# A change to a kernel

A Trainium2 kernel in raw Bass. Each change is traced through the code before it is run; then its result is given, and at the end why.

## The inputs

From the reference program:

~~~python
D_MODEL = 1024
BATCH = 1
SEQ = 256
DEPTH = 2
CHUNK = 64
N_META = 16
NORM_EPS = 1e-6
HEAD_DIM = 64
MIX_WIDTH = D_MODEL
ATTN_HEADS = MIX_WIDTH // 2 // HEAD_DIM
KV_HEADS = ATTN_HEADS // 4
Q_PER_KV = ATTN_HEADS // KV_HEADS
ATTN_Q = ATTN_HEADS * HEAD_DIM
ATTN_KV = KV_HEADS * HEAD_DIM
ATTN_COLS = ATTN_Q + 2 * ATTN_KV
WINDOW = 128
WINDOW_CHUNKS = WINDOW // CHUNK
RWKV_HEADS = MIX_WIDTH // 4 // HEAD_DIM
RWKV_W = RWKV_HEADS * HEAD_DIM
W_RANK = 64
A_RANK = 64
G_RANK = 128
RWKV_COLS = 3 * RWKV_W + W_RANK + A_RANK + G_RANK
GN_EPS = 64e-5
CONV_CH = MIX_WIDTH - ATTN_Q - RWKV_W
CONV_K = 31
CONV_COLS = 2 * CONV_CH
IN_COLS = ATTN_COLS + RWKV_COLS + CONV_COLS
PEER_HEADS = 8
N_KEYS = 128
N_EXPERTS = N_KEYS * N_KEYS
PEER_TOPK = 16
PEER_QDIM = 256
PEER_HALF = PEER_QDIM // 2
PEER_BLOCK = 256
kernel_name = "hymba_rwkv7_conformer_swa_peer_trunk"
_drawn_inputs = setup_inputs
def setup_inputs(seed: int = 0) -> dict:
    key = jax.random.key(seed)
    ks = iter(jax.random.split(key, 40))
    nrm = lambda shape, scale: jax.random.normal(next(ks), shape, jnp.float32) * scale
    return {
        "x": nrm((BATCH, SEQ, D_MODEL), 1.0),
        "meta": nrm((N_META, D_MODEL), 1.0),
        "norm1_g": 1.0 + nrm((DEPTH, D_MODEL), 0.02),
        "w_in": nrm((DEPTH, D_MODEL, IN_COLS), D_MODEL ** -0.5),
        "q_norm_g": 1.0 + nrm((DEPTH, HEAD_DIM), 0.02),
        "k_norm_g": 1.0 + nrm((DEPTH, HEAD_DIM), 0.02),
        "attn_sinks": nrm((DEPTH, ATTN_HEADS), 0.5),
        "rwkv_mu": 0.5 + nrm((DEPTH, RWKV_COLS), 0.2),
        "rwkv_w0": -1.0 + nrm((DEPTH, RWKV_W), 0.5),
        "rwkv_w_lora": nrm((DEPTH, W_RANK, RWKV_W), 0.1),
        "rwkv_a0": nrm((DEPTH, RWKV_W), 0.1),
        "rwkv_a_lora": nrm((DEPTH, A_RANK, RWKV_W), 0.5 * A_RANK ** -0.5),
        "rwkv_g_lora": nrm((DEPTH, G_RANK, RWKV_W), G_RANK ** -0.5),
        "rwkv_k_k": 0.85 + nrm((DEPTH, RWKV_W), 0.05),
        "rwkv_k_a": 1.0 + nrm((DEPTH, RWKV_W), 0.05),
        "rwkv_r_k": nrm((DEPTH, RWKV_HEADS, HEAD_DIM), 0.1),
        "rwkv_gn_g": 1.0 + nrm((DEPTH, RWKV_W), 0.02),
        "rwkv_gn_b": nrm((DEPTH, RWKV_W), 0.02),
        "conv_w": nrm((DEPTH, CONV_K, CONV_CH), CONV_K ** -0.5),
        "conv_b": nrm((DEPTH, CONV_CH), 0.02),
        "conv_ln_g": 1.0 + nrm((DEPTH, CONV_CH), 0.02),
        "conv_ln_b": nrm((DEPTH, CONV_CH), 0.02),
        "w_out": nrm((DEPTH, MIX_WIDTH, D_MODEL), 0.5 * MIX_WIDTH ** -0.5),
        "norm2_g": 1.0 + nrm((DEPTH, D_MODEL), 0.02),
        "peer_wq": nrm((DEPTH, D_MODEL, PEER_HEADS * PEER_QDIM), D_MODEL ** -0.5),
        "peer_keys": nrm((DEPTH, PEER_HEADS, 2, N_KEYS, PEER_HALF), PEER_HALF ** -0.5),
        "peer_u": nrm((DEPTH, N_EXPERTS, D_MODEL), D_MODEL ** -0.5),
        "peer_v": nrm((DEPTH, N_EXPERTS, D_MODEL), PEER_HEADS ** -0.5),
    }
def setup_inputs(seed=0):
    import zlib
    import numpy as np
    out = dict(_drawn_inputs(seed))
    spreads = {}
    factors = {'q_norm_g': 3.131,
     'k_norm_g': 3.554,
     'rwkv_k_k': 21.988,
     'rwkv_gn_b': 2.805,
     'conv_ln_b': 2.776,
     'attn_sinks': 64.0}
    for name, (base, spread) in spreads.items():
        noise = np.random.default_rng([zlib.crc32(name.encode()), seed]).standard_normal(out[name].shape)
        drawn = base * np.exp(spread * noise) if base else spread * noise
        out[name] = __import__('jax').numpy.asarray(drawn.astype(out[name].dtype))
    for name, factor in factors.items():
        out[name] = (out[name] * factor).astype(out[name].dtype)
    return out
~~~

## The kernel

This version passes the check below. Parts that the changes do not touch are left out, as marked.

~~~python
from contextlib import ExitStack
import numpy as np
import concourse.bass as bass
from concourse import mybir
ALU = mybir.AluOpType
ACT = mybir.ActivationFunctionType
AX = mybir.AxisListType
F32 = mybir.dt.float32
F32R = mybir.dt.float32r
U32 = mybir.dt.uint32
P = 128
D = 1024
DC = D // P
SEQ = 256
NMETA = 16
T = SEQ + NMETA
DEPTH = 2
# ... lines 18 to 20 left out
CHUNK = 64
# ... lines 22 to 26 left out
NOUT = D // P
NCH = -(-T // CHUNK)
PAD = NCH * CHUNK - T
TP = NCH * CHUNK
LEVELS = (1, 2, 4, 8, 16, 32)
# ... lines 32 to 38 left out
TILES = ((0, NMETA), (NMETA, P), (NMETA + P, P))
NT = len(TILES)
NEG = -3.0e38
FAR = 1.0e30
VEC = dict(norm1=(0, 8), norm2=(8, 8), qg=(16, 1), kg=(17, 1), mu=(18, 8), w0=(26, 2), a0=(28, 2), k_k=(30, 2),
           k_a=(32, 2), r_k=(34, 2), gn_g=(36, 2), gn_b=(38, 2), conv_b=(40, 2), ln_g=(42, 2), ln_b=(44, 2),
           conv_w=(46, 2 * CONV_K), sink=(46 + 2 * CONV_K, AH))
NVEC = 46 + 2 * CONV_K + AH
RES = dict(ident=(0, P), ones=(P, P), iota=(2 * P, P), norm_eps=(3 * P, 1), gn_eps=(3 * P + 1, 1), fold=(3 * P + 2, 32))
NRES = 3 * P + 34
# ... lines 49 to 55 stand in the diff
NH = 4
UN = 12
AHEAD = 3
NPROJ = NZ + NOUT + NQ
NU0 = NPROJ
NV0 = NU0 + NKEYS
NW = NV0 + NKEYS
NP = NV0 + AHEAD
# ... lines 64 to 78 left out
class Layer:
    def __init__(self, l):
        self.last = l == DEPTH - 1
        self.t0 = NMETA if self.last else 0
# ... lines 83 to 105 left out
PACKED = TILES[0]
SCN = [[1 if x == PACKED else 4 for x in L.tiles] for L in LAYERS]
SC0 = [sum(sum(SCN[m]) for m in range(l)) for l in range(DEPTH)]
A0 = [sum(2 * len(LAYERS[m].tiles) for m in range(l)) for l in range(DEPTH + 1)]
KEYS_OF = (NMETA, 144, 208)
V_TILES = (("z", 0, P, (0, 0)), ("z", P, 16, (0, 1)), ("vcat", 0, P, (1, 0)), ("vcat", P, 80, (1, 1)))
Q2_AT = [(1, 0, 0, T), (2, 0, 0, T), (7, 0, 0, T), (0, 0, 0, T), (1, T, 0, 512 - T), (2, T, 512 - T, 2 * T - 512)]
# ... lines 113 to 119 stand in the diff
def constants():
    res = np.zeros((P, NRES), np.float32)
    res[:, 0:P] = np.eye(P)
    res[:, P:2 * P] = 1.0
    res[:, 2 * P:3 * P] = np.arange(P)[None]
    res[:, 3 * P] = NORM_EPS
    res[:, 3 * P + 1] = GN_EPS
    res[:, 3 * P + 2:] = np.arange(P)[:, None] % 32 == np.arange(32)[None]
    mix = np.zeros((P, NMIX), np.float32)
    def put(name, a):
        a = np.asarray(a, np.float32)
        mix[:a.shape[0], MIX[name][0]:MIX[name][0] + MIX[name][1]] = a.reshape(a.shape[0], -1)
    p = np.arange(P)
    put("blk", p[:, None] // HD == p[None] // HD)
    s, t = np.arange(CHUNK)[:, None], np.arange(CHUNK)[None]
    both = lambda a: np.concatenate([a, a], 0)
    put("mask4", both(np.stack([s < t, s <= t, s < t, s <= t], 1)))
    put("id2", both(s == t))
    cross = lambda b, r, c: (r // (2 * b) == c // (2 * b)) & ((r // b) % 2 == 1) & ((c // b) % 2 == 0)
# ... lines 139 to 144 stand in the diff
        k = np.asarray(keys)[None]
        qc, kc = (q - NMETA) // CHUNK, (k - NMETA) // CHUNK
        ok = (k < NMETA) | ((kc <= qc) & (kc >= qc - 1))
        return np.where(ok, np.abs(q - k), FAR)
    put("distA", dist(NMETA, range(0, 144)))
    put("distB", dist(NMETA + P, list(range(16)) + list(range(80, 272))))
    return res, mix
class Link:
    def __init__(self, eng, sem):
        self.eng, self.sem, self.n = eng, sem, 0
# ... lines 155 to 168 left out
def bc(ap, axis, n):
# ... lines 170 to 172 left out
    return a.broadcast_to(shape)
def trunk(nc, h0, vec, res_c, mix_c, lora_c, keys_c, w_c, u_c, v_c, ur_c, out):
    with ExitStack() as ctx:
        def sb(name, cols, dt=F32, parts=P):
            return ctx.enter_context(nc.sbuf_tensor(name, [parts, cols], dt))
        def twice(raw, low, cols):
            with nc.sbuf_tensor(raw, [P, cols], F32) as a:
                pass
            return a, sb(low, cols, F32R)
        def sem(name):
            return ctx.enter_context(nc.semaphore(name))
        h_t = sb("h", DC * T)
        xh_t = sb("x_hi", DC * T, F32R)
        xn_t, xl_t = twice("x", "x_lo", DC * T)
        res_t = sb("res", NRES)
        vec_t = sb("vecs", DEPTH * NVEC)
        whi_t = sb("w_hi", NH * D, F32R)
        wraw_t, wlo_t = twice("w", "w_lo", NL * D)
# ... lines 191 to 197 stand in the diff
        tok = lambda t: t[:, :].rearrange("p (c t) -> p c t", c=DC)
        xn, xh, xl = tok(xn_t), tok(xh_t), tok(xl_t)
        vecs = vec_t[:, :].rearrange("p (l n) -> p l n", l=DEPTH)
        ring = lambda t: t[:, :].rearrange("p (s k c) -> p s k c", k=DC, c=P)
        whi, wlo = ring(whi_t), ring(wlo_t)
        sel = sel_t[:, :].rearrange("p (s t) -> p s t", s=3)
        ohB = ohB_t[:, :].rearrange("p (b t n) -> p b t n", b=2, t=OHT)
# ... lines 205 to 218 left out
        def res(name):
            a, n = RES[name]
            return res_t[:, a:a + n]
        ident, ones, iota, fold = res("ident"), res("ones"), res("iota"), res("fold")
        def vcol(l, name, i=0, parts=slice(0, P)):
            a = VEC[name][0] + i
            return vecs[parts, l, a:a + 1]
        A = Arena(arena_t)
        mix_m = A.take(NMIX)
        lora = A.take(4 * P).rearrange("p (s n) -> p s n", s=2)
        sq = A.take(DC * T).rearrange("p (c t) -> p c t", c=DC)
# ... lines 230 to 239 left out
        alrh = A.take(4 * TP).rearrange("p (m j t) -> p m j t", m=2, j=2)
        al, rh = alrh[:, 0], alrh[:, 1]
        be_ka = A.take(4 * TP)
        be, ka = (be_ka[:, i * 2 * TP:(i + 1) * 2 * TP].rearrange("p (j t) -> p j t", j=2) for i in range(2))
        dall = two(TP)
        yT = two(TP)
        t1, t2, t3 = two(), two(), two(TP)
# ... lines 247 to 251 left out
        lw, cum = two(TP), two(TP)
        aa = two()
        dinv, dexc = two(TP), two(TP)
# ... lines 255 to 257 left out
        gram = A.take(NCH * 2 * 4 * CHUNK).rearrange("p (c j m t) -> p c j m t", c=NCH, j=2, m=4)
        cm = A.take(2 * TP).rearrange("p (j c t) -> p j c t", j=2, c=NCH)
# ... lines 260 to 271 left out
        qn = sq[:, 0:5, :]
# ... lines 273 to 292 left out
        gsum = A.take(PH)
        sc = A.take(NT * NQ * P).rearrange("p (s m n) -> p s m n", s=NT, m=NQ)
        assert A.at <= ARENA - 2 * D
        topi_u = topi.bitcast(U32).rearrange("p (h s k) -> p h s k", h=PH, s=2)
        fi_u = fi.bitcast(U32)
        fa_u = fa.bitcast(U32)
        def mix(name, parts=P):
            a, n = MIX[name]
# ... lines 301 to 309 stand in the diff
        s_w = [sem(f"weights_loaded_{i}") for i in range(NL)]
        s_hi = sem("weights_high_ready")
        s_lo = sem("weights_low_ready")
# ... lines 313 to 318 stand in the diff
        s_xh = sem("x_high_ready")
        s_xl = sem("x_low_ready")
        s_ea = sem("evacuated_by_act")
        s_ed = sem("evacuated_by_dve")
        s_th = sem("tanh_ready")
        s_sg = sem("sigmoid_hg_ready")
        s_zs = sem("shifted_ready")
        s_om = sem("stay_factors_ready")
# ... lines 327 to 402 left out
                yield A0[l] + i, s, q, KEYS_OF[s], kcat if s == 2 else qn[:, 4, :]
        def high_of(l, n):
            at = (l * NW + n) % NH * D
            return whi_t[:, at:at + D]
        def low_of(l, n, t):
            at = (l * NW + n) % NL * D
            return t[:, at:at + D]
# ... lines 410 to 418 stand in the diff
                    sp.wait_ge(s_use, l * NW + n - NL + 1 + UN * it)
                sp.dma_start(wraw_t[:, slot * D:(slot + 1) * D], src).then_inc(s_w[slot], 16)
            for l in range(DEPTH):
                if l:
                    sp.wait_ge(s_use, (l - 1) * NW + NV0 + 16)
                    sp.dma_start(mix_m, mix_c).then_inc(s_mix, 16)
                    sp.dma_start(lora.rearrange("p s n -> p (s n)"), lora_c[l]).then_inc(s_mix, 16)
                for n in range(NL):
                    load(l, n, w_c[l, n])
                if l == 0:
                    sp.dma_start(mix_m, mix_c).then_inc(s_mix, 16)
                    sp.dma_start(lora.rearrange("p s n -> p (s n)"), lora_c[l]).then_inc(s_mix, 16)
                times(sp, NL, NPROJ, lambda n, it: load(l, n, w_c[l, UN * it + n], it))
                sp.wait_ge(s_xn, (2 * l + 2) * DC)
                sp.dma_start(keys.rearrange("p m n -> p (m n)"), keys_c[l]).then_inc(s_keys, 16)
                for first, src in ((NU0, u_c), (NV0, v_c)):
                    times(sp, first, first + NKEYS, lambda n, it: load(l, n, src[l, UN * it + n - first], it))
            for b, (tt, hh) in enumerate(BLOCKS):
                sp.wait_ge(s_don[b % 2], b // 2 + 1)
                sp.dma_start(out[tt * P:(tt + 1) * P, hh * HALF:(hh + 1) * HALF],
                             done_t[:, b * HALF:(b + 1) * HALF]).then_inc(s_out, 16)
            sp.wait_ge(s_out, 16 * len(BLOCKS))
        @block.gpsimd
        def _(pool):
            nc.gpsimd.memset(zero_t[:, :], 0.0).then_inc(s_zero, 1)
# ... lines 444 to 451 left out
            for l in range(DEPTH):
# ... lines 453 to 456 left out
                for k in range(CONV_K):
                    for j in range(2):
                        dst = cacc if k == 0 else ctmp
                        ins = g.tensor_scalar(dst[:, j, :], cu[:, j, k:k + T], vcol(l, "conv_w", j * CONV_K + k),
                                              vcol(l, "conv_b", j) if k == 0 else None, ALU.mult,
                                              *((ALU.add,) if k == 0 else ()))
# ... lines 463 to 467 left out
                    if k:
                        ins = g.tensor_tensor(cacc[:, :, :], cacc[:, :, :], ctmp[:, :, :], ALU.add)
# ... lines 470 to 485 left out
        def _(act):
# ... lines 487 to 492 left out
            def root(a, pieces=None, scale=1.0, eps=0.0):
                for dst, src in pieces or ((a, a),):
                    ins = nc.scalar.activation(dst, src, ACT.Sqrt, scale=scale, bias=eps)
# ... lines 496 to 501 left out
            def norm_scale(l, k):
                act.wait_ge(s_ss, 2 * l + k + 1)
# ... lines 504 to 515 left out
                    if k != 1:
                        act.wait_ge(s_xn, (2 * l + k // 2) * DC + c + 1)
                    nc.scalar.copy(xh[:, c, t0:T], src[:, c, t0:T]).then_inc(s_xh, 1)
            def square(l, k, c):
                act.wait_ge(s_ed, l * NOUT + c + 1) if k else act.wait_ge(s_hd, DC * (l - 1) + c + 1)
                nc.scalar.activation(sq[:, c, :], h[:, c, :], ACT.Square).then_inc(s_sq, 1)
            def squares(l):
                if l:
# ... lines 524 to 531 stand in the diff
                nc.scalar.copy(dst, ps[:, 1 + n % 2, 0:nt]).then_inc(s_ea, 1)
            def evacuate_stay(l, n):
                c = RWKV[n]
                high(l, n + AHEAD)
                if n == 0:
                    act.wait_ge(s_om, l + 1)
                act.wait_ge(s_use, l * NW + n + 1)
                nc.scalar.activation(zs[:, c, :], ps[:, 1 + n % 2, 0:T], ACT.Identity,
                                     scale=stay[:, c:c + 1]).then_inc(s_ea, 1)
            def attention(l):
                yield
                act.wait_ge(s_q2s, l + 1)
                root(qn, [(qn[:, min(c, 4), t0:t0 + n], ps[:, bank, at:at + n])
                           for c, (bank, at, t0, n) in enumerate(Q2_AT)], 1.0 / HD,
# ... lines 546 to 548 left out
                for n, s, q, nk, _ in groups(l):
# ... lines 550 to 564 left out
                        act.wait_ge(s_to, n)
                    for b, (k0, kn) in enumerate(splits(nk)):
                        ins = nc.scalar.copy(pT[0:kn, b, :, 0:nq],
                                             ps[0:kn, 1 + b, :].rearrange("p (h n) -> p h n", h=4)[:, :, 0:nq])
                    ins.then_inc(s_tpc, 1)
                    yield
                    yield
                    act.wait_ge(s_to, n + 1)
# ... lines 573 to 578 stand in the diff
                if l == 0:
                    for n in range(AHEAD):
                        high(0, n)
                norm_scale(l, 0)
                x_high(l, 0, xn)
                for n in range(3):
                    evacuate_stay(l, n)
                act.wait_ge(s_zs, NR * l + 1)
# ... lines 587 to 601 left out
                for j in range(2):
                    nc.scalar.activation(t2[:, j, :], zs[:, 2 + j, :], ACT.Square,
# ... lines 604 to 616 left out
                nc.scalar.activation(dall[:, :, :], cum[:, :, :], ACT.Exp).then_inc(s_ad, 1)
                nc.scalar.activation(dinv[:, :, :], cum[:, :, :], ACT.Exp, scale=-1.0).then_inc(s_ad, 1)
                nc.scalar.activation(dexc[:, :, :], lw[:, :, :], ACT.Exp).then_inc(s_ad, 1)
# ... lines 620 to 633 left out
                for b in range(len(LEVELS) - 1):
                    for j in range(2):
                        act.wait_ge(s_x, 2 * (len(LEVELS) - 1) * l + 2 * b + j + 1)
                        src = ps[:, 3 + j, 0:NCH * CHUNK].rearrange("p (c t) -> p c t", c=NCH)
# ... lines 638 to 640 left out
                for k, (c0, cn, bank) in enumerate(WU):
                    if bank != WU_DVE:
                        act.wait_ge(s_wu, len(WU) * l + k + 1)
                        nc.scalar.activation(wu[:, c0:c0 + cn].rearrange("p c j m n -> p (c j m n)"),
                                             ps[:, bank, 0:2 * P * cn], ACT.Copy, scale=-1.0).then_inc(s_wua, 1)
                for _ in range(5):
                    after(steps)
                for k, (c0, cn, bank) in enumerate(YB):
                    act.wait_ge(s_cy, len(YB) * l + k + 1)
                    dst = yT[:, :, c0 * CHUNK:(c0 + cn) * CHUNK].rearrange("p j (c t) -> p j c t", c=cn)
                    nc.scalar.copy(dst, ps[:, bank, 0:P * cn].rearrange("p (c j t) -> p j c t", c=cn,
# ... lines 652 to 669 left out
                for m in range(NOUT):
# ... lines 671 to 673 left out
                square(l, 1, NOUT - 1)
                norm_scale(l, 1)
                x_high(l, 2, xn, L.t0)
                for m in range(NQ):
                    if m == 0:
                        act.wait_ge(s_xn, (2 * l + 2) * DC)
                    evacuate(l, NZ + NOUT + m, pq[:, m, L.t0:T], L.nt)
# ... lines 681 to 730 left out
        @block.tensor
        def _(pe):
            def mm(out_, lhsT, rhs, start, stop):
                return nc.tensor.matmul(out_, lhsT, rhs, start=start, stop=stop, skip_group_check=True)
            req = [0]
            def asked():
                req[0] += 1
# ... lines 738 to 749 stand in the diff
                for c in range(DC):
                    if ready:
                        ready(c)
                    mm(out_of(c), a[:, c, :], hi_of(c), c == 0, False)
                    mm(out_of(c), a[:, c, :], lo_of(c), False, False)
                    last = mm(out_of(c), b[:, c, :], hi_of(c), False, c == DC - 1)
                last.then_inc(s_use, 1)
            def project(l, n, t0=0, it=0, bank=None, nt=None, ready=None):
                t1_ = T if nt is None else t0 + nt
                o = ps[:, 1 + n % 2 if bank is None else bank, 0:t1_ - t0]
                tile(l, n, lambda c: o, lambda c: xh[:, c, t0:t1_], lambda c: xl[:, c, t0:t1_], it, ready)
            def attention(l):
                pe.wait_ge(s_q2, l + 1)
                pe.wait_ge(s_ea, l * (NZ + NQ) + NZ)
                for c, (bank, at, t0, n) in enumerate(Q2_AT):
                    last = mm(ps[:, bank, at:at + n], blk, sq[:, min(c, 4), t0:t0 + n], True, True)
# ... lines 766 to 776 left out
                def scores(n, s, q, nk, kt):
                    r = slice(q * HD, (q + 1) * HD)
                    q0, nq = TILES[s]
                    for c in range(4):
                        last = mm(ps[0:nq, 1 + c // 2, (c % 2) * nk:(c % 2 + 1) * nk], qn[r, c, q0:q0 + nq],
                                  kt[r, 0:nk], True, True)
                    last.then_inc(s_ts, 1)
                for n, s, q, nk, kt in groups(l):
# ... lines 785 to 804 left out
                    for c in range(4):
                        for b, (k0, kn) in enumerate(splits(nk)):
                            last = mm(ps[q * HD:(q + 1) * HD, 1, c * P:c * P + nq],
                                      vkey[0:kn, max(s, 1) - 1, b, q * HD:(q + 1) * HD], pT[0:kn, b, c, 0:nq],
                                      b == 0, k0 + kn == nk)
                    last.then_inc(s_to, 1)
                    yield
            def x_split(l, k):
# ... lines 813 to 824 stand in the diff
                        pe.wait_ge(s_ea, l * (NZ + NQ) + n - 1)
                        if n < NR + 2:
                            pe.wait_ge(s_zs, NR * l + n - 1)
# ... lines 828 to 833 stand in the diff
                            mm(ps[:, 3 + j, 0:T], lora[0:HD, 0, j * P:(j + 1) * P], th[0:HD, :],
                               True, True).then_inc(s_lora, 1)
                        for j in range(2):
                            mm(ps[:, 5 + j, 0:T], lora[HD:P, 0, j * P:(j + 1) * P], zs[HD:P, 6, :],
                               True, True).then_inc(s_lora, 1)
                        for j in range(2):
                            mm(ps[:, 7 if j == 0 else 0, 0:T], lora[:, 1, j * P:(j + 1) * P], sg[:, :],
                               True, True).then_inc(s_lora, 1)
                    if n == KK_AT:
                        pe.wait_ge(s_ag, 6 * l + 6)
                        pe.wait_ge(s_k2, 2 * l + 2)
                        for j in range(2):
                            last = mm(ps[:, 3 + j, 0:T], blk, t2[:, j, :], True, True)
                        last.then_inc(s_pd, 1)
                    if n == RK_AT:
                        asked()
                        for j in range(2):
                            last = mm(ps[:, 5 + j, 0:T], blk, t1[:, j, :], True, True)
# ... lines 852 to 856 left out
                for c in range(NCH):
                    if c >= 4:
                        pe.wait_ge(s_tmc, l * NCH + c - 3)
                    w = slice(c * CHUNK, (c + 1) * CHUNK)
                    for m, src in enumerate((t3, ka, be, al)):
                        for j in range(2):
                            for r in HALVES:
                                last = mm(ps[r, 3 + c % 4, (2 * m + j) * HD:(2 * m + j + 1) * HD], src[r, j, w],
# ... lines 865 to 868 left out
                for c in range(NCH):
                    if c >= 2:
                        pe.wait_ge(s_grc, l * NCH + c - 1)
                    w = slice(c * CHUNK, (c + 1) * CHUNK)
                    for j in range(2):
                        for m, a in enumerate((ka, be)):
                            for r in HALVES:
                                mm(ps[r, 5 + c % 2, (j * 4 + 2 * m) * CHUNK:(j * 4 + 2 * m + 2) * CHUNK],
                                   a[r, j, w], alrh[r, :, j, w], True, True)
                        for r in HALVES:
                            last = mm(ps[r, 3 + j, c * CHUNK:(c + 1) * CHUNK], al[r, j, w], be[r, j, w], True, True)
# ... lines 880 to 882 left out
                def product(bank, a, b_, j):
                    for c in range(NCH):
                        for r in HALVES:
                            last = mm(ps[r, bank, c * CHUNK:(c + 1) * CHUNK], a[r, j, c, :], b_[r, j, c, :], True, True)
                    return last
                def quads(out_, a, b_, start=False):
                    for j in range(2):
                        for r in HALVES:
                            last = mm(out_(r, j), a(r, j), b_(r, j), start and j == 0, True)
                    return last
                part = lambda bank, c: lambda r, j: ps[r, bank, (2 * c + j) * HD:(2 * c + j + 1) * HD]
# ... lines 894 to 899 left out
                nlev = len(LEVELS) - 1
# ... lines 901 to 917 left out
                for k, (c0, cn, bank) in enumerate(WU):
                    for j in range(2):
                        pe.wait_ge(s_tt, 2 * (nlev + 1) * l + 2 * nlev + j + 1)
                        for c in range(c0, c0 + cn):
                            for r in HALVES:
                                at = (2 * (c - c0) + j) * P
                                last = mm(ps[r, bank, at:at + P].rearrange("p (m n) -> p m n", m=2), tt_[r, j, c, :],
# ... lines 925 to 929 left out
                def solved(c):
                    for k, (c0, cn, bank) in enumerate(WU):
                        if c0 == c:
                            if bank == WU_DVE:
# ... lines 934 to 948 left out
                yb = lambda c: [(bank, c - c0) for c0, cn, bank in YB if c0 <= c < c0 + cn][0]
# ... lines 950 to 954 left out
                for c in range(1, NCH):
# ... lines 956 to 960 left out
                    w = slice(c * CHUNK, (c + 1) * CHUNK)
# ... lines 962 to 968 left out
                for j in range(2):
                    last = mm(ps[:, 3 + j, 0:T], blk, yT[:, j, PAD:TP], True, True)
# ... lines 971 to 973 left out
                for j in range(2):
                    last = mm(ps[:, 5, 0:T], ones, cacc[:, j, :], j == 0, j == 1)
# ... lines 976 to 978 left out
                for j in range(2):
                    last = mm(ps[:, 3 + j, 0:T], blk, t2[:, j, :], True, True)
# ... lines 981 to 983 left out
                for j in range(2):
                    last = mm(ps[:, 5, 0:T], ones, ctmp[:, j, :], j == 0, j == 1)
                last.then_inc(s_pd, 1)
                for _ in steps:
                    pass
                asked()
                warm(WARM["norm"], 0)
                for m in range(NOUT):
                    n = NZ + m
                    if m >= 2:
                        pe.wait_ge(s_ed, l * NOUT + m - 1)
# ... lines 995 to 1003 stand in the diff
                    if m >= 2:
                        pe.wait_ge(s_ea, l * (NZ + NQ) + NZ + m - 1)
                    project(l, n, L.t0, ready=None if m else x_split(l, 2))
                pe.wait_ge(s_xd, l + 1)
                for c in range(DC):
                    last = mm(ps[:, 7 if c < 4 else 0, c % 4 * P:(c % 4 + 1) * P],
                              xs_rep[:, c * P:(c + 1) * P], ident, True, True)
# ... lines 1011 to 1013 left out
                for s, (t0, nt) in enumerate(L.tiles):
                    for g in range(SCN[l][s]):
# ... lines 1016 to 1018 left out
                        for m in range(4):
                            if SCN[l][s] == 1:
                                for q in range(PACK):
                                    last = mm(ps[32 * q:32 * q + 32, 5 + k % 2, m * P:(m + 1) * P],
                                              pq[:, 4 * q + m, t0:t0 + 32], keys[:, 4 * q + m, :], True, True)
                            else:
                                last = mm(ps[0:nt, 5 + k % 2, m * P:(m + 1) * P], pq[:, 4 * g + m, t0:t0 + nt],
# ... lines 1026 to 1033 left out
                def spread(k, it=0):
# ... lines 1035 to 1037 left out
                    for t in range(OHT):
                        last = mm(ps[:, GATE_BANKS[k % 2], t * P:(t + 1) * P], ohB[:, k % 2, t, :],
# ... lines 1040 to 1046 left out
                mm(ps[:, IOTA_BANK, 0:P], ident, iota, True, True)
                for s, (t0, nt) in enumerate(L.tiles):
                    for m in range(3):
                        if SCN[l][s] == 1:
                            for q in range(PACK):
                                r = slice(32 * q, 32 * q + nt)
                                last = mm(ps[32 * q:32 * q + 32, (5, 6, 0)[s], m * P:m * P + nt],
# ... lines 1054 to 1057 left out
                s, r = len(L.tiles) - 1, slice(P - NG, P)
                for q in range(REP):
                    last = mm(ps[NG * q:NG * (q + 1), 0, 3 * P:3 * P + 3 * SLOTS].rearrange("p (m n) -> p m n", m=3),
# ... lines 1061 to 1076 left out
                def chunk(i, c):
                    g = l * NW + NV0 + i
                    mm(ps[:, c, 0:2 * L.nd], whi[:, g % NH, c, :], act_both[:, i % UB, 0:2 * L.nd], i == 0, True)
                    return mm(ps[:, c, 0:L.nd], wlo[:, g % NL, c, :], act_pair(L, i)[0], False, True)
# ... lines 1081 to 1089 left out
                for c in range(DC):
                    mm(ps[:, c, 2 * L.nd:2 * L.nd + NG], g_sum[:, c * P:(c + 1) * P], fold, False, True)
# ... lines 1092 to 1109 left out
        def _(dve):
# ... lines 1111 to 1132 left out
                v.tensor_tensor(dst[:, c, t0:T], src[:, c, t0:T], xh[:, c, t0:T].bitcast(F32),
                                ALU.subtract).then_inc(s_xl, 1)
            def norm(l, k, t0=0):
                scaled(var)
                for c in range(DC):
                    v.scalar_tensor_tensor(xn[:, c, t0:T], h[:, c, t0:T], vcol(l, "norm2" if k else "norm1", c),
                                           var[:, t0:T], ALU.mult, ALU.mult).then_inc(s_xn, 1)
# ... lines 1140 to 1145 stand in the diff
                return ps[:, bank, 0:NCH * CHUNK].rearrange("p (c t) -> p c t", c=NCH)
            def attention(l):
                L = LAYERS[l]
                yield
                yield
                yield
                dve.wait_ge(s_qs, l + 1)
# ... lines 1153 to 1159 left out
                for src, dst in ((qn[:, 4, :], kcat), (z[:, ZV, 1:T + 1], vcat)):
                    link(v.tensor_copy(dst[:, 0:NMETA], src[:, 0:NMETA]))
                    ins = v.tensor_copy(dst[:, NMETA:208], src[:, 80:T])
# ... lines 1163 to 1169 left out
                for n, s, q, nk, _ in groups(l):
# ... lines 1171 to 1176 left out
                    dist = mix(("distM", "distA", "distB")[s], nq)
# ... lines 1178 to 1180 left out
                    for qq in range(2):
                        dve.wait_ge(s_ts, n + qq + 1)
                        for c in range(4):
                            hh = 4 * qq + c
                            ins = v.scalar_tensor_tensor(pr[:, hh, :], dist, -SLOPES[hh] * HD ** 0.5,
                                                         ps[0:nq, 1 + c // 2, (c % 2) * nk:(c % 2 + 1) * nk],
                                                         ALU.mult, ALU.add)
# ... lines 1188 to 1194 left out
                    v.tensor_tensor(es, sink, m_, ALU.subtract).then_inc(s_te, 1)
                    yield
                    yield
                    dve.wait_ge(s_ted, n // 2 + 1)
                    link(v.tensor_tensor(rs, rs, es, ALU.add))
                    link(v.reciprocal(rd, rs))
                    v.tensor_tensor(pr, pr, bc(rd, 2, nk), ALU.mult).then_inc(s_tn, 1)
# ... lines 1202 to 1208 stand in the diff
                norm(l, 0)
                dve.wait_ge(s_mix, 32 * (l + 1))
                def shift(n):
                    c = RWKV[n]
                    dve.wait_ge(s_ea, l * (NZ + NQ) + n + 1)
                    v.scalar_tensor_tensor(zs[:, c, 1:T], ps[:, 1 + n % 2, 0:T - 1], vcol(l, "mu", c), zs[:, c, 1:T],
                                           ALU.mult, ALU.add).then_inc(s_zs, 1)
                for n in range(6):
# ... lines 1217 to 1230 stand in the diff
                    ins = v.tensor_scalar(t2[:, j, :], ps[:, 3 + j, 0:T], 1e-12, None, ALU.max)
                    link(ins) if j == 0 else ins.then_inc(s_var, 1)
                for a in (al, be, ka, rh):
                    link(v.memset(a[:, :, 0:PAD], 0.0))
                for j in range(2):
                    link(v.tensor_scalar(t1[:, j, :], aa[:, j, :], -1.0, vcol(l, "k_a", j), ALU.add, ALU.mult))
                dve.wait_ge(s_zs, NR * (l + 1))
                link(v.scalar_tensor_tensor(km[:, :, :], t1[:, :, :], 1.0, k_, ALU.add, ALU.mult))
# ... lines 1239 to 1243 left out
                v.tensor_copy(t3[:, :, PAD:TP], v_).then_inc(s_fm, 1)
# ... lines 1245 to 1253 left out
                w = slice(PAD, TP)
# ... lines 1255 to 1259 left out
                v.tensor_tensor(sq[:, 0:5, :], z[:, ZQ:ZQ + 5, 1:T + 1], z[:, ZQ:ZQ + 5, 1:T + 1],
                                ALU.mult).then_inc(s_q2, 1)
                steps = attention(l)
                nlev = len(LEVELS) - 1
# ... lines 1264 to 1272 left out
                for j in range(2):
                    link(v.tensor_tensor(ti[:, j], ps[:, 3 + j, 0:NCH * CHUNK].rearrange("p (c t) -> p c t", c=NCH),
                                         bc(negm1, 1, NCH), ALU.mult))
                    link(v.tensor_tensor(ti[:, j], ti[:, j], bc(id2, 1, NCH), ALU.add))
                    cms(j, 0).then_inc(s_ti, 1)
                    link(v.tensor_tensor(tt_[:, j], gram[:, :, j, 2, :], bc(negm1T, 1, NCH), ALU.mult))
                    v.tensor_tensor(tt_[:, j], tt_[:, j], bc(id2, 1, NCH), ALU.add).then_inc(s_tt, 1)
# ... lines 1280 to 1296 left out
                k, (c0, cn, bank) = [(k, x) for k, x in enumerate(WU) if x[2] == WU_DVE][0]
                dve.wait_ge(s_wu, len(WU) * l + k + 1)
                v.tensor_scalar(wu[:, c0:c0 + cn].rearrange("p c j m n -> p (c j m n)"), ps[:, bank, 0:2 * P * cn], -1.0,
                                None, ALU.mult).then_inc(s_wud, 1)
                after(steps)
                def carry(c):
                    dve.wait_ge(s_n, (NCH - 1) * l + c + 1)
                    v.tensor_tensor(state[:, c], ps[:, 5, c * P:(c + 1) * P].rearrange("p (j n) -> p j n", j=2),
                                    bc(dall[:, :, (c + 1) * CHUNK - 1], 2, HD), ALU.mult).then_inc(s_st, 1)
# ... lines 1306 to 1308 left out
                v.tensor_tensor(step[:, 1:NCH - 1].rearrange("p c j n -> p (c j) n"),
                                ps[:, 0, P:P * (NCH - 1)].rearrange("p (x n) -> p x n", n=HD), bc(id2, 1, 2 * n),
                                ALU.add).then_inc(s_gc, 1)
                after(steps)
                dve.wait_ge(s_r, l + 1)
                v.tensor_tensor(rh[:, :, CHUNK:TP].rearrange("p j (c t) -> p j c t", c=NCH - 1),
                                ps[:, 3, :].rearrange("p (c j t) -> p j c t", c=NCH - 1, j=2),
                                rh[:, :, CHUNK:TP].rearrange("p j (c t) -> p j c t", c=NCH - 1),
                                ALU.add).then_inc(s_rc, 1)
# ... lines 1318 to 1321 left out
                for j in range(2):
                    link(v.scalar_tensor_tensor(t1[:, j, :], ps[:, 3 + j, 0:T], -1.0 / HD, yT[:, j, PAD:TP],
                                                ALU.mult, ALU.add))
# ... lines 1325 to 1327 left out
                for j in range(2):
                    link(v.scalar_tensor_tensor(cacc[:, j, :], ps[:, 5, 0:T], -1.0 / (2 * P), cacc[:, j, :],
                                                ALU.mult, ALU.add))
# ... lines 1331 to 1338 left out
                for j in range(2):
                    ins = v.tensor_scalar(ctmp[:, j, :], ctmp[:, j, :], vcol(l, "ln_g", j), vcol(l, "ln_b", j),
                                          ALU.mult, ALU.add)
                    link(ins) if j == 0 else ins.then_inc(s_ar, 1)
                link(v.tensor_tensor(t1[:, :, :], t1[:, :, :], t2[:, :, :], ALU.mult))
                for j in range(2):
                    link(v.tensor_scalar(t1[:, j, :], t1[:, j, :], vcol(l, "gn_g", j), vcol(l, "gn_b", j),
                                         ALU.mult, ALU.add))
                link(v.tensor_tensor(t1[:, :, :], t1[:, :, :], bonus[:, :, :], ALU.add))
                ask_pe(v.tensor_tensor(cat[:, 4:6, :], t1[:, :, :], gg[:, :, :], ALU.mult))
                for c in range(4):
                    x_low(l, 1, cat, xl, L.t0, c)
                act_done(1)
                v.tensor_tensor(cat[:, 6:8, :], ctmp[:, :, :], cu[:, :, 0:T], ALU.mult).then_inc(s_cat, 1)
                for c in (4, 5, 6, 7):
                    x_low(l, 1, cat, xl, L.t0, c)
                for m in range(NOUT):
# ... lines 1356 to 1361 stand in the diff
                v.tensor_tensor(xs_rep.rearrange("p (c q t) -> p c q t", c=DC, q=REP),
                                bc(xh[:, :, TG:T].bitcast(F32), 2, REP), bc(xl[:, :, TG:T].bitcast(F32), 2, REP),
                                ALU.add).then_inc(s_xd, 1)
                for s in range(len(L.tiles)):
                    dve.wait_ge(s_sc, SC0[l] + sum(SCN[l][:s + 1]))
                    ph = PH // PACK if SCN[l][s] == 1 else PH
                    nt, nk = P, ph * TOPK
# ... lines 1369 to 1386 left out
                    link(v.tensor_tensor(cb, bc(topv[0:nt, 0:ph, 0, :], 3, TOPK), bc(topv[0:nt, 0:ph, 1, :], 2, TOPK),
                                         ALU.add))
# ... lines 1389 to 1397 left out
                    for p in range(2):
# ... lines 1399 to 1401 left out
                        link(v.tensor_reduce(chosen[0:nt, s, 1 + p, 0:nk], e4, AX.X, ALU.add))
# ... lines 1403 to 1406 left out
                for s in range(len(L.tiles)):
                    ph = PH // PACK if SCN[l][s] == 1 else PH
                    gh = chosen[:, s, 0, 0:ph * TOPK].rearrange("p (h k) -> p h k", h=ph)
                    link(v.tensor_reduce(gsum[:, 0:ph], gh, AX.X, ALU.add))
# ... lines 1411 to 1416 left out
                if l:
                    link(v.tensor_scalar(g_dot, g_dot, float(l * NEXP), None, ALU.add))
                v.scalar_tensor_tensor(g_idx, g_at, float(NKEYS), g_dot, ALU.mult, ALU.add).then_inc(s_ix, 1)
# ... lines 1420 to 1446 left out
                def apply(k):
                    n = L.split + k + 1
                    w = slice(OHT * k, OHT * (k + 1))
# ... lines 1450 to 1478 left out
                def expert_dot(m):
                    r = landed(m)
                    v.tensor_tensor_reduce(r, r, xs_rep, 1.0, 0.0, ALU.mult, ALU.add,
                                           g_dot[:, m:m + 1]).then_inc(s_rf, 1)
                def expert_sum(m):
# ... lines 1484 to 1489 left out
                    else:
                        dve.wait_ge(s_rf, 2 * SLOTS * l + SLOTS + m)
                        v.scalar_tensor_tensor(g_sum, r, g_dot[:, m:m + 1], g_sum, ALU.mult, ALU.add).then_inc(s_rf, 1)
# ... lines 1493 to 1501 left out
                for c in range(DC):
# ... lines 1503 to 1507 left out
                    link(v.tensor_tensor(hc, hc, ps[:, c, 0:L.nd], ALU.add))
                    v.tensor_tensor(ha, ha, ps[:, c, L.nd:2 * L.nd + NG], ALU.add).then_inc(s_hd, 1)
# ... lines 1510 to 1518 left out
def lay_out(a):
    f = {k: np.asarray(v) for k, v in a.items()}
    tokens = np.concatenate([f["meta"], f["x"][0]], 0)
    h0 = tokens.T.reshape(DC, P, T).transpose(1, 0, 2).reshape(P, DC * T)
    res, mix = constants()
    vec = np.zeros((P, DEPTH, NVEC), np.float32)
    lora = np.zeros((DEPTH, P, 2, 2 * P), np.float32)
    attn, rwkv = 768, 1024
    q_cols = np.concatenate([np.arange(HD) + HD * hh for c in range(4) for hh in (c, c + 4)])
    time_mix = np.concatenate([attn + P * c + np.arange(P) for c in RWKV])
    cols = np.concatenate([time_mix, attn + rwkv + np.arange(512), q_cols, 512 + np.arange(256)])
    rows = np.concatenate([q_cols, 512 + np.arange(512)])
    w, u, keys = [], [], []
    for l in range(DEPTH):
        def put(name, value):
            at, n = VEC[name]
            vec[:, l, at:at + n] = value
        for name, key in (("norm1", "norm1_g"), ("norm2", "norm2_g"), ("mu", "rwkv_mu"), ("w0", "rwkv_w0"),
# ... lines 1537 to 1539 left out
            put(name, f[key][l].reshape(-1, P).T)
        put("qg", np.concatenate([f["q_norm_g"][l]] * 2)[:, None])
        put("kg", np.concatenate([f["k_norm_g"][l]] * 2)[:, None])
        put("conv_w", f["conv_w"][l].reshape(CONV_K, 2, P).transpose(2, 1, 0).reshape(P, 2 * CONV_K))
        put("sink", np.broadcast_to(f["attn_sinks"][l], (P, AH)))
# ... lines 1545 to 1547 left out
        w.append(np.concatenate([weight_tiles(f["w_in"][l][:, cols]), weight_tiles(f["w_out"][l][rows]),
# ... lines 1549 to 1551 left out
    return dict(h0=h0, vec=vec.reshape(P, DEPTH * NVEC), res_c=res, mix_c=mix,
                lora_c=lora.reshape(DEPTH, P, 4 * P), keys_c=np.stack(keys), w_c=np.stack(w), u_c=np.stack(u),
                ur_c=f["peer_u"].reshape(DEPTH * NEXP, D),
                v_c=f["peer_v"].reshape(DEPTH, NKEYS, P, D))
def kernel(**inputs):
    import concourse.bacc as bacc
    from concourse.bass_utils import run_bass_kernel_spmd
    arrays = {k: np.ascontiguousarray(a) for k, a in lay_out(inputs).items()}
# ... lines 1560 to 1566 left out
~~~

## The check

Each version is built for the chip and then run in the instruction-level simulator with its race detector on. The run must end, and the outputs must be finite and agree with the reference within bounds. A version can fail by a data race, a semaphore race, a deadlock, NaN or inf, wrong values, a read of memory that it has not written, or a refusal by the build. The simulator fills memory that was never written with NaN and refuses most reads of bytes that still belong to an earlier tile. The race detector takes semaphore waits and drains, with what follows from them, as order. Queue order serves between TensorE's matmuls and transposes, except in the row-tile case below; on another engine it does not order a compute instruction's write after an earlier compute instruction's read, whatever the distance. It also counts as data races, when nothing orders them, two engines on one PSUM bank and 32-partition quadrant, reads included; two matmuls from different row tiles of one tiling mode into one bank and quadrant; and two Pool instructions in which different Q7 cores both read or both write the same 16 partitions, the cores being counted from each operand's start partition. A wait on an engine's compute instruction covers its earlier compute instructions. Most reads of SBUF or PSUM bytes last written under another tensor's name are refused, padding included.

## Change 1, to the kernel above

~~~diff
--- before.py
+++ after.py
@@ -49,7 +49,7 @@
 MIX = {}
 NMIX = 0
 for _name, _n in (("blk", P), ("mask4", 4 * CHUNK), ("id2", CHUNK), ("negm1", CHUNK), ("negm1T", CHUNK),
-                  ("mT", (len(LEVELS) - 1) * CHUNK), ("distM", NMETA), ("distA", 144), ("distB", 208)):
+                  ("mT", (len(LEVELS) - 1) * CHUNK), ("keep", TP), ("distM", NMETA), ("distA", 144), ("distB", 208)):
     MIX[_name] = (NMIX, _n)
     NMIX += _n
 NL = 6
@@ -113,7 +113,8 @@
 WU, WU_DVE = ((0, 2, 3), (2, 2, 4), (4, 1, 7)), 4
 YB = ((0, 4, 6), (4, 1, 4))
 HALVES = (slice(0, HD), slice(HD, P))
-WARM = dict(first=30, norm=14)
+WARM = dict(first=36, norm=14)
+SQ_DVE = 6
 PE_STEPS = 7
 REQUESTS = 6
 SLOPES = [2.0 ** (-8.0 * (h + 1) / AH) for h in range(AH)]
@@ -139,6 +140,7 @@
     put("negm1", both(-1.0 * cross(1, s, t)))
     put("negm1T", both(-1.0 * cross(1, t, s)))
     put("mT", both(np.stack([cross(b, t, s) for b in LEVELS[1:]], 1)))
+    put("keep", np.broadcast_to(np.arange(TP) % CHUNK > 0, (P, TP)))
     put("distM", np.abs(np.arange(NMETA)[:, None] - np.arange(NMETA)[None]))
     def dist(q0, keys):
         q = q0 + np.arange(P)[:, None]
@@ -191,7 +193,7 @@
         sel_t = sb("sel", 3 * T)
         ohB_t = sb("onehots_j", 2 * OHT * P)
         ohA_t = sb("onehots_i", 2 * OHT * P)
-        zero_t = sb("zeros", P)
+        zero_t = sb("zeros", P + 2)
         arena_t = sb("arena", ARENA)
         ps = ctx.enter_context(nc.psum_tensor("ps", [P, 8, 512], F32))
         h = h_t[:, :].rearrange("p (c t) -> p c t", c=DC)
@@ -301,9 +303,11 @@
             return mix_m[0:parts, a:a + n]
         blk = mix("blk")
         mask4 = mix("mask4")
-        id2, negm1, negm1T = mix("id2"), mix("negm1"), mix("negm1T")
+        id2, negm1, negm1T, keep = mix("id2"), mix("negm1"), mix("negm1T"), mix("keep")
         mT = mix("mT").rearrange("p (b t) -> p b t", b=len(LEVELS) - 1)
-        s_h = sem("first_loads")
+        s_h0 = [sem(f"tokens_loaded_{half}") for half in range(2)]
+        s_res = sem("constants_loaded")
+        s_vec = sem("vectors_loaded")
         s_zero = sem("zeros_set")
         s_mix = sem("mixer_constants_loaded")
         s_keys = sem("keys_loaded")
@@ -313,6 +317,7 @@
         s_lv = sem("v_weights_low_ready")
         s_use = sem("weight_tile_used")
         s_sq = sem("squares_ready")
+        s_qa = sem("squares_added")
         s_ss = sem("square_sums_ready")
         s_xn = sem("normed_ready")
         s_cat = sem("mixed_ready")
@@ -410,9 +415,12 @@
         block = ctx.enter_context(nc.Block())
         @block.sync
         def _(sp):
-            sp.dma_start(h_t[:, :], h0).then_inc(s_h, 16)
-            sp.dma_start(res_t[:, :], res_c).then_inc(s_h, 16)
-            sp.dma_start(vec_t[:, :], vec).then_inc(s_h, 16)
+            for half in range(2):
+                w = slice(half * DC * T // 2, (half + 1) * DC * T // 2)
+                sp.dma_start(h_t[:, w], h0[:, w]).then_inc(s_h0[half], 16)
+                if half == 0:
+                    sp.dma_start(res_t[:, :], res_c).then_inc(s_res, 16)
+            sp.dma_start(vec_t[:, :], vec).then_inc(s_vec, 16)
             def load(l, n, src, it=0):
                 slot = (l * NW + n) % NL
                 if l or n >= NL:
@@ -524,8 +532,10 @@
                     for c in range(DC):
                         square(l, 0, c)
                 else:
-                    act.wait_ge(s_h, 48)
-                    nc.scalar.activation(sq[:, :, :], h[:, :, :], ACT.Square).then_inc(s_sq, DC)
+                    for half in range(2):
+                        w = slice(half * DC // 2, (half + 1) * DC // 2)
+                        act.wait_ge(s_h0[half], 16)
+                        nc.scalar.activation(sq[:, w, :], h[:, w, :], ACT.Square).then_inc(s_sq, DC // 2)
             def evacuate(l, n, dst, nt):
                 high(l, n + AHEAD)
                 act.wait_ge(s_use, l * NW + n + 1)
@@ -573,6 +583,10 @@
                     nc.scalar.copy(cat[q * HD:(q + 1) * HD, 0:4, q0:q0 + nq],
                                    ps[q * HD:(q + 1) * HD, 1, :].rearrange("p (h n) -> p h n",
                                                                            h=4)[:, :, 0:nq]).then_inc(s_toc, 1)
+            act.wait_ge(s_zero, 1)
+            nc.scalar.activation(zero_t[:, P:P + 1], zero_t[:, 0:1], ACT.Sqrt)
+            act.wait_ge(s_res, 16)
+            act.wait_ge(s_vec, 16)
             for l in range(DEPTH):
                 L = LAYERS[l]
                 squares(l)
@@ -738,12 +752,14 @@
                 pe.wait_ge(s_pe, req[0])
             def warm(n, bank):
                 for _ in range(n):
-                    mm(ps[:, bank, 0:P], zero_t[:, :], zero_t[:, :], True, True)
-            def square_sum(l, k, c):
-                pe.wait_ge(s_sq, (2 * l + k) * DC + c + 1)
-                last = mm(ps[:, 0, 0:T], ones, sq[:, c, :], c == 0, c == DC - 1)
-                if c == DC - 1:
-                    last.then_inc(s_ss, 1)
+                    mm(ps[:, bank, 0:P], zero_t[:, 0:P], zero_t[:, 0:P], True, True)
+            def square_sums(l, k):
+                if k:
+                    pe.wait_ge(s_qa, (SQ_DVE - 1) * (l + 1))
+                for c in (0, *range(SQ_DVE, DC)) if k else range(DC):
+                    pe.wait_ge(s_sq, (2 * l + k) * DC + c + 1)
+                    last = mm(ps[:, 0, 0:T], ones, sq[:, c, :], c == 0, c == DC - 1)
+                last.then_inc(s_ss, 1)
             def tile(l, n, out_of, hi_of, lo_of, it=0, ready=None):
                 a, b = whi[:, (l * NW + n) % NH], wlo[:, (l * NW + n) % NL]
                 pe.wait_ge(s_lo, l * NP + n + 1 + UN * it)
@@ -813,12 +829,11 @@
                 return lambda c: pe.wait_ge(s_xl, (3 * l + k) * DC + c + 1)
             for l in range(DEPTH):
                 if l == 0:
-                    pe.wait_ge(s_h, 48)
                     pe.wait_ge(s_zero, 1)
-                pe.wait_ge(s_mix, 32 * (l + 1))
-                for c in range(DC):
-                    square_sum(l, 0, c)
-                warm(WARM["norm" if l else "first"], 3)
+                    warm(WARM["first"], 3)
+                    pe.wait_ge(s_res, 16)
+                square_sums(l, 0)
+                warm(WARM["norm"], 3)
                 L = LAYERS[l]
                 def proj_in(n):
                     if n >= 2:
@@ -828,6 +843,7 @@
                     project(l, n, ready=None if n else x_split(l, 0))
                 for n in range(NZ):
                     if n == LORA_AT:
+                        pe.wait_ge(s_mix, 32 * (l + 1))
                         pe.wait_ge(s_th, l + 1)
                         pe.wait_ge(s_sg, l + 1)
                         for j in range(2):
@@ -995,9 +1011,7 @@
                     else:
                         pe.wait_ge(s_ea, l * (NZ + NQ) + NZ)
                     project(l, n, L.t0, ready=None if m else x_split(l, 1))
-                    if m:
-                        square_sum(l, 1, m - 1)
-                square_sum(l, 1, NOUT - 1)
+                square_sums(l, 1)
                 warm(WARM["norm"], 3)
                 for m in range(NQ):
                     n = NZ + NOUT + m
@@ -1140,6 +1154,11 @@
                     if c:
                         x_low(l, 2 * k, xn, xl, t0, c - 1)
                 x_low(l, 2 * k, xn, xl, t0, DC - 1)
+            def add_square(l, c):
+                dve.wait_ge(s_sq, (2 * l + 1) * DC + c + 1)
+                if c > 1:
+                    dve.wait_ge(s_qa, (SQ_DVE - 1) * l + c - 1)
+                v.tensor_tensor(sq[:, 0, :], sq[:, 0, :], sq[:, c, :], ALU.add).then_inc(s_qa, 1)
             def cms(j, b):
                 return v.tensor_tensor(cm[:, j], gram[:, :, j, 2, :], bc(mT[:, b], 1, NCH), ALU.mult)
             def update(bank):
@@ -1202,7 +1221,10 @@
                     yield
             for l in range(DEPTH):
                 if l == 0:
-                    dve.wait_ge(s_h, 48)
+                    dve.wait_ge(s_vec, 16)
+                    dve.wait_ge(s_res, 16)
+                    for half in range(2):
+                        dve.wait_ge(s_h0[half], 16)
                 L = LAYERS[l]
                 at = VEC["mu"][0]
                 v.tensor_scalar(stay, vecs[:, l, at:at + NR], -1.0, 1.0, ALU.mult, ALU.add).then_inc(s_om, 1)
@@ -1217,14 +1239,12 @@
                     shift(n)
                 r_, k_, v_ = zs[:, 0:2, :], zs[:, 2:4, :], zs[:, 4:6, :]
                 link(v.memset(lw[:, :, 0:PAD], 0.0))
+                shift(6)
                 dve.wait_ge(s_ag, 6 * (l + 1))
                 link(v.tensor_scalar(lw[:, :, PAD:TP], ea[:, :, :], -float(np.exp(-0.5)), None, ALU.mult))
-                for j in range(2):
-                    for c in range(NCH):
-                        w = slice(c * CHUNK, (c + 1) * CHUNK)
-                        link(v.tensor_tensor_scan(cum[:, j, w], ones[:, 0:CHUNK], lw[:, j, w], 0.0,
-                                                  ALU.mult, ALU.add))
-                    shift(6 + j)
+                shift(7)
+                for j in range(2):
+                    link(v.tensor_tensor_scan(cum[:, j, :], keep, lw[:, j, :], 0.0, ALU.mult, ALU.add))
                 v.tensor_tensor(lw[:, :, :], cum[:, :, :], lw[:, :, :], ALU.subtract).then_inc(s_ar, 1)
                 pe_done()
                 for j in range(2):
@@ -1356,6 +1376,8 @@
                     dve.wait_ge(s_use, l * NW + NZ + m + 1)
                     v.tensor_tensor(h[:, m, L.t0:T], h[:, m, L.t0:T], ps[:, 1 + (NZ + m) % 2, 0:L.nt],
                                     ALU.add).then_inc(s_ed, 1)
+                    if 2 <= m <= SQ_DVE:
+                        add_square(l, m - 1)
                 dve.wait_ge(s_ed, (l + 1) * NOUT)
                 norm(l, 1, L.t0)
                 dve.wait_ge(s_xl, (3 * l + 3) * DC)
~~~

### Trace

1. Hunks in order.
 - `MIX` gains `keep`, TP = 320 columns (T = 272, NCH = 5, PAD = 48). NMIX goes from 1264 to 1584.
 - `WARM["first"]` becomes 36, and `SQ_DVE = 6` is new.
 - `put("keep", ...)` writes 0 at columns 0, 64, ..., 256 and 1 elsewhere.
 - `zero_t` grows to P + 2 columns.
 - `s_h` is split into `s_h0[0..1]`, `s_res` and `s_vec`; `s_qa` is added.
 - SP loads h in two halves with res between them, then vec.
 - ACT `squares(0)` works by halves, a dummy Sqrt writes `zero_t[:, P]`, and waits on `s_res` and `s_vec` are added.
 - PE `warm` reads `zero_t[:, 0:P]`. `square_sums` replaces the per-chunk sums in bank 0. The `s_h` wait goes and the `s_mix` wait moves to `LORA_AT`.
 - DVE gets `add_square`, split initial waits, whole-row scans with `keep`, and moved shifts 6 and 7.

2. Initial loads. Half 0 covers columns 0:1088, which is chunks 0..3; half 1 covers 1088:2176, chunks 4..7. The ACT slices `half * DC // 2` give 0:4 and 4:8, matching the DMAs. Each half has its own semaphore and one DMA, so 16 means that DMA has landed. The Trainium skill's DMA page warns about two DMAs in flight sharing one semaphore; here none of the four first loads share one. `s_sq` receives 4 + 4 = 8, the same total as DC before.

3. Readers of res, vec and h. ACT waits `s_res` and `s_vec` before its layer loop, so `norm_scale`'s eps and later per-partition operands are covered. DVE waits all four before `stay` and `norm`. PE reads `ones` in `square_sums(0, 0)` after `s_res`; its squares come from ACT through `s_sq`. In the printed lines PE reads neither vec nor h directly. Pool reads `vcol(l, "conv_w", ...)`; its waits are in lines left out. Its input `cu` derives from projections computed after ACT had waited `s_vec`. No printed line remains that names `s_h`.

4. Dummy Sqrt. Pool's memset covers all 130 columns and increments `s_zero`; ACT waits for it before reading column 0 and writing column 128. PE reads 0:128 only, so the ACT write touches none of its bytes. Sqrt(0) is 0.

5. PE warm-up. Layer 0 issues 36 matmuls into bank 3 after `s_zero`, when no other engine has data there. Layer 1 sums first. Its eight waits on `s_sq` reach 24, and ACT's squares wait `s_hd`, so DVE has evacuated all eight banks before warm writes bank 3. Bank 0's first write waits for square 0, itself after the evacuation of bank 0.

6. Does anything on PE read mix or lora before the new `s_mix` wait? Before `LORA_AT` the PE does sums with `ones` (res), warm with zeros and input projections with whi, wlo, xh and xl. The first `lora` matmul follows the wait. The `blk` matmuls at KK_AT, whose position against LORA_AT is left out, wait `s_ag` 6l + 6, which needs the LoRA results. Attention and the grams follow the loop or depend on later results. DVE retains `dve.wait_ge(s_mix, 32 * (l + 1))` before its own mix reads, `keep` included. The two DMAs per layer sum to exactly 32, so the target needs both.

7. Scan semantics. The old form was `1 * state + lw`, restarted each 64 columns with 0.0. The new form is `keep * state + lw` over 320 columns. At column 64, keep = 0 gives lw[64]; at 65, state + lw[65]. That equals the old result for finite state. Columns 0:48 of lw are memset to 0 and linked, columns 48:320 are written and linked, so the scan reads written, finite values. Shapes are [128, 320] for all three tensors, all starting at partition 0. No two-quadrant input arises.

8. Do the moved shifts deadlock? `shift(6)` now precedes the `s_ag` wait. It needs ACT's evacuation 6, which needs PE tile 6, which needs `s_ea` at 5 and `s_zs` at 5; shifts 0..5 precede. Formerly shift 6 and 7 both stood before the `s_ar` increment, so ACT could not have required that increment for evacuations 6 and 7. The `link` increments passed on the way feed DVE's own chain. If ACT evacuates 6 only after `s_ag` work, that work still needs no shift beyond 6. PE tile 8 waits `s_zs` 7 and tile 9 waits 8; both now arrive no later relative to DVE work than before. Shift 7 comes before both scans. The order of `s_zs` increments is still 7 then 8.

9. Does moving the shifts disturb lw? The memset is linked, shift 6 touches only zs and PSUM bank 1, and shift 7 touches zs and bank 2. Each waits `s_ea` for its tile, so ACT's read of that bank has completed; PE's next write to it waits `s_zs`.

10. `add_square`. DVE calls occur at m = 2..6, so c = 1..5: five increments per layer. c = 1 waits `s_sq` (2l+1)*8 + 2, which covers ACT's writes of sq[0] and sq[1]. c = 2 waits `s_qa` 5l + 1, and c = 5 waits 5l + 4, closing the in-place read-after-write that DVE's queue alone does not order. In layer 1 the first add needs no wait on the previous add: its sq[0] was rewritten by ACT, and that is waited for.

11. PE side for k = 1: wait `s_qa` 5(l+1), that is 5 and 10, then c in (0, 6, 7). Start is at c = 0 and stop at c = 7. The sum is (sq0 + ... + sq5) + sq6 + sq7, all eight chunks once. `s_ss` gets one increment, as `norm_scale` expects. Bank 0 has one group and no interleaving.

12. Could the adds form a cycle? At m = 6 DVE needs square 5, which needs `s_ed` for m = 5, already incremented. The ACT lines around m (671 to 673) are left out; a `high` for the next tile there would need a use of a tile that DVE's own `s_use` wait at m has already passed. PE at m waits for evacuation m - 2, and DVE is always at or beyond that point.

13. Reuse of sq. `qn` aliases sq[0:5], but DVE's new write to sq[0] follows ACT's square 0, whose own ordering is unchanged. The later rewrite by ACT in layer 1 follows `norm_scale(0, 1)`, whose `s_ss` follows `s_qa`, so DVE's reads of sq[1..5] have finished. The keys DMA waits `s_xn`, after that same chain.

14. Arena. Mix plus lora grows from 1776 to 2096 columns. In layer 1 both are reloaded after `s_use` reaches NV0 + 16, over whatever layer 0's expert phase laid there. The overlays (lines 260 to 292) and ARENA are left out, so neither the total nor the extra 320 columns' tenants can be checked.

15. Weighing: every printed count closes. The riskiest new access is DVE's in-place accumulation into sq[:, 0], closed by `dve.wait_ge(s_qa, (SQ_DVE - 1) * l + c - 1)` and PE's `s_qa` wait. The remaining doubt is the arena growth under unseen lines. The forecast is that the version passes.

Verdict before the run: it passes the check (chance of passing: 84 in 100).

### Result

The version passed the check. It also gave the right result on a Trainium2 chip.

## Why change 1 passed

A near version failed with a data race:

~~~text
RaceCondition: Single-core race (core 0)
READ(zeros) without proper synchronization with prior op WRITE(zeros) which is Activation instruction #1, but this READ is only synchronized with Activation instructions through #0.
Prior Instruction I-2057 : ACT Activation wait:S[zeros_set]>=1 out=[dt.float32@zeros_set+1:[[128, 128], [1, 1]]] in=[dt.float32@zeros_set:[[128, 128], [1, 1]], 0, 1, 0] func=ActivationFunctionType.Sqrt 
[cut]
~~~

From that version to this one:

~~~diff
--- before.py
+++ after.py
@@ -194,5 +194,5 @@
         ohB_t = sb("onehots_j", 2 * OHT * P)
         ohA_t = sb("onehots_i", 2 * OHT * P)
-        zero_t = sb("zeros", P)
+        zero_t = sb("zeros", P + 2)
         arena_t = sb("arena", ARENA)
         ps = ctx.enter_context(nc.psum_tensor("ps", [P, 8, 512], F32))
@@ -585,5 +585,5 @@
                                                                            h=4)[:, :, 0:nq]).then_inc(s_toc, 1)
             act.wait_ge(s_zero, 1)
-            nc.scalar.activation(zero_t[:, 1:2], zero_t[:, 0:1], ACT.Sqrt)
+            nc.scalar.activation(zero_t[:, P:P + 1], zero_t[:, 0:1], ACT.Sqrt)
             act.wait_ge(s_res, 16)
             act.wait_ge(s_vec, 16)
@@ -753,5 +753,5 @@
             def warm(n, bank):
                 for _ in range(n):
-                    mm(ps[:, bank, 0:P], zero_t[:, :], zero_t[:, :], True, True)
+                    mm(ps[:, bank, 0:P], zero_t[:, 0:P], zero_t[:, 0:P], True, True)
             def square_sums(l, k):
                 if k:
~~~

The change adds an ACT write into a buffer that TensorE reads. It could most easily have broken there: `nc.scalar.activation(zero_t[:, P:P + 1], zero_t[:, 0:1], ACT.Sqrt)` carries no increment, and the first 36 warm-up matmuls wait only for Pool's memset through `pe.wait_ge(s_zero, 1)`. Nothing orders these matmuls and the Sqrt; the later warm-ups follow waits on `s_sq`, which cover it.

Disjoint bytes keep it right. `sb("zeros", P + 2)` gives columns 0 to 129. ACT writes column 128, and `mm(ps[:, bank, 0:P], zero_t[:, 0:P], zero_t[:, 0:P], True, True)` reads columns 0 to 127. ACT and PE share only reads of column 0, after the memset.

In the near version the buffer had 128 columns, the Sqrt wrote `zero_t[:, 1:2]` and the matmul read `zero_t[:, :]`. The message names the Sqrt (I-2057, output at offset 1) as the write that a later read of `zeros` is not synchronized with. The reader is cut off; it is likely a warm-up matmul.

The rule comes from the check as stated and the message: overlapping accesses by two engines, at least one of them a write, need a semaphore wait, or what follows from one, between them, and the written value is irrelevant. Sqrt of 0 rewrites 0, so harm on a chip from the near version is doubtful and not run.

The trace in hindsight. The forecast was right. Step 4 decided it: "PE reads 0:128 only, so the ACT write touches none of its bytes". The in-place adds that step 15 called riskiest close as well: five `s_qa` increments per layer, PE waits of 5 and 10, and waits of 5l + 1 to 5l + 4 between adds.

Step 3 (Pool's vector reads), step 6 (the position of KK_AT against LORA_AT), step 8 (ACT's evacuation of tile 6), step 12 (ACT's lines around m) and step 14 (arena growth of 320 columns) rested partly on left-out lines. The pass settles those doubts for the check. The chip run gave the right result, but does not by itself prove an ordering there.

To carry over. When a change adds a dummy instruction that only preloads an activation table, compare its output bytes with every other engine's reads of that buffer. Either keep them disjoint or order them, even if the value written equals the one already there.
